# Gated hybrid block: two attention branches, a convolution and spatial gating

A Trainium2 kernel in Tile, and a series of changes to it. Each change is traced through the code, then its result is given.

The kernel normalises 256 tokens of width 2048, runs four gated branches and sums their projections in `merged`, then applies an output projection, a residual add and a final norm. Weights arrive in the order of `weight_plan()` through three `st` slots and are split by ScalarE and VectorE into `hi` and `lo` parts in `sp` (the last four blocks' `hi` parts in `wh`), so that TensorE can form float32-like products in PSUM. Branch stages are queued with `later` and issued by `tick`, so a stage's code is placed between later projections. Large intermediates share slots by tag: 8 KiB tiles under `t8`, 16 KiB tiles under `y` and `m16`, and matmul outputs under `mm` and `a2`. Tile orders every reader behind its writer and every reuse of a slot behind the old tile's last reader.

## The inputs

The reference program's inputs, by name, type and shape:

~~~text
x: float32 [1, 256, 2048]
norm_g: float32 [1, 2048]
w_in: float32 [1, 2048, 18432]
conv_w: float32 [1, 31, 1024]
conv_b: float32 [1, 1024]
conv_ln_g: float32 [1, 1024]
conv_ln_b: float32 [1, 1024]
sgu_ln_g: float32 [1, 1024]
sgu_ln_b: float32 [1, 1024]
sgu_w: float32 [1, 8, 128, 128]
sgu_b: float32 [1, 8, 128]
w_branch: float32 [1, 4, 1024, 2048]
w_gate: float32 [1, 2048, 8192]
b_gate: float32 [1, 8192]
w_out: float32 [1, 2048, 2048]
final_g: float32 [2048]
~~~

## The kernel

This version passes the check below.

~~~python
from contextlib import ExitStack
import numpy as np
import concourse.bass as bass
import concourse.tile as tile
from concourse import mybir
from concourse._compat import with_exitstack
F32 = mybir.dt.float32
F32R = mybir.dt.float32r
AF = mybir.ActivationFunctionType
ALU = mybir.AluOpType
AX = mybir.AxisListType
P = 128
S = 256
D = 2048
KD = D // P
BW = 1024
KB = BW // P
NH = 8
TAPS = 31
EPS = 1e-6
SCALE = 128 ** -0.5
NEG = -1.0e30
SPLIT_AHEAD = 300
CONV_BEHIND = 100
OFF = dict(a_q=0, a_k=1024, a_v=2048, a_g=3072, b_a=4096, b_b=5120, b_g=6144,
           c_u=7168, c_v=8192, c_g=9216, d_q=10240, d_k=13312, d_v=16384, d_g=17408)
BRANCH = dict(a=0, b=1, c=2, d=3)
def weight_plan():
    plan = []
    def t(name, i):
        plan.append(("in", OFF[name] // P + i))
    def n(name):
        for c in range(2):
            for q in range(4):
                plan.append(("inN", OFF[name] // 512 + c, q))
    def gate(b):
        for c in range(4):
            for q in range(4):
                plan.append(("gateN", BRANCH[b] * 4 + c, q))
            for q in range(2):
                plan.append(("brN", BRANCH[b], c, q))
    n("d_v")
    for i in range(8):
        t("b_a", i)
        t("b_b", i)
    for h in range(0, NH, 2):
        t("d_g", h)
        t("d_g", h + 1)
        for hh in (h, h + 1):
            for g in range(3):
                t("d_q", 8 * g + hh)
                t("d_k", 8 * g + hh)
    gate("d")
    for i in range(8):
        t("b_g", i)
    gate("b")
    n("a_v")
    for h in range(0, NH, 2):
        t("a_g", h)
        t("a_g", h + 1)
        for hh in (h, h + 1):
            t("a_q", hh)
            t("a_k", hh)
    gate("a")
    n("c_v")
    for i in range(8):
        t("c_u", i)
        t("c_g", i)
    gate("c")
    for c in range(4):
        for q in range(4):
            plan.append(("out", c, q))
    return plan
C_ID, C_TRI, C_ONE, C_NEGM, C_SEL = 0, 128, 256, 384, 768
C_N = 784
V_NG, V_CW, V_CB, V_LG, V_LB = 0, 16, 264, 272, 280
V_N = 288
@with_exitstack
def hybrid_block(ctx: ExitStack, tc, w, x, xT, vec, bg, cst, dmask, sgu_wT, sgu_lg, sgu_lb, sgu_b, final_g, out):
    nc = tc.nc
    V, A, T = nc.vector, nc.scalar, nc.tensor
    cp = ctx.enter_context(tc.tile_pool(name="cst", bufs=1))
    big = ctx.enter_context(tc.tile_pool(name="big", bufs=1))
    y_p = ctx.enter_context(tc.tile_pool(name="y", bufs=1))
    t8_p = ctx.enter_context(tc.tile_pool(name="t8", bufs=4))
    st_p = ctx.enter_context(tc.tile_pool(name="st", bufs=3))
    sp_p = ctx.enter_context(tc.tile_pool(name="sp", bufs=5))
    ev_p = ctx.enter_context(tc.tile_pool(name="ev", bufs=2))
    qk_p = ctx.enter_context(tc.tile_pool(name="qk", bufs=5))
    sc_p = ctx.enter_context(tc.tile_pool(name="sc", bufs=3))
    sm_p = ctx.enter_context(tc.tile_pool(name="sm", bufs=4))
    gt_p = ctx.enter_context(tc.tile_pool(name="gt", bufs=2))
    ps_mm = ctx.enter_context(tc.tile_pool(name="psm", bufs=2, space=bass.MemoryType.PSUM))
    ps_2 = ctx.enter_context(tc.tile_pool(name="ps2", bufs=1, space=bass.MemoryType.PSUM))
    ps_s = ctx.enter_context(tc.tile_pool(name="pss", bufs=2, space=bass.MemoryType.PSUM))
    plan = weight_plan()
    pos = [0]
    def load_weights(expect, pieces=1, between=None):
        i = pos[0]
        assert plan[i] == expect, (plan[i], expect)
        pos[0] += 1
        st = st_p.tile([P, 2048], F32, tag="st", name="st")
        n = 2048 // pieces
        for c in range(pieces):
            nc.sync.dma_start(st[:, c * n:(c + 1) * n], w[i][:, c * n:(c + 1) * n])
            if between is not None:
                between(c)
        return st
    def split(hi, lo, src):
        A.activation(hi, src, AF.Copy)
        V.tensor_sub(lo, src, hi.bitcast(F32))
    def next_weights(expect, his=None, los=None):
        st = load_weights(expect)
        res = []
        for c in range(2):
            hi = his[c] if his else sp_p.tile([P, 1024], F32R, tag="hi", name="hi")[:]
            lo = los[c] if los else sp_p.tile([P, 1024], F32R, tag="lo", name="lo")[:]
            with tc.high_priority(SPLIT_AHEAD):
                split(hi, lo, st[:, c * 1024:(c + 1) * 1024])
            res.append((hi, lo))
        return res
    pending = []
    def later(n, fn):
        pending.append([n, fn])
    def tick():
        due = []
        for e in list(pending):
            e[0] -= 1
            if e[0] <= 0:
                pending.remove(e)
                due.append(e[1])
        for fn in due:
            fn()
    def flush():
        while pending:
            tick()
    vec_sb = cp.tile([P, V_N], F32, name="vec_sb")
    nc.scalar.dma_start(vec_sb[:, 0:V_CW], vec[:, 0:V_CW])
    cst_sb = cp.tile([P, C_N], F32, name="cst_sb")
    warm = sm_p.tile([P, 2], F32, tag="rc", bufs=1, name="warm")
    nc.gpsimd.memset(warm[:], 1.0)
    A.activation(warm[:], warm[:], AF.Copy)
    ident = cst_sb[:, C_ID:C_ID + P]
    tri = cst_sb[:, C_TRI:C_TRI + P]
    ones = cst_sb[:, C_ONE:C_ONE + P]
    negm = cst_sb[:, C_NEGM:C_NEGM + 384]
    def rsqrt(dst, src, n, shape):
        w = shape[1]
        sc = ev_p.tile([P, 2, w], F32, tag="bt" if w == S else f"rs{w}", name="rs")
        vp, sq = sc[:, 0, :], sc[:, 1, :]
        V.tensor_scalar(vp, src, 1.0 / n, EPS, op0=ALU.mult, op1=ALU.add)
        A.activation(sq, vp, AF.Sqrt)
        V.reciprocal(dst, sq)
        if shape[1] == 1:
            V.scalar_tensor_tensor(sq, dst, vp, dst, op0=ALU.mult, op1=ALU.mult)
        else:
            V.tensor_mul(sq, dst, dst)
            V.tensor_mul(sq, sq, vp)
        V.tensor_scalar(sq, sq, -0.5, 1.5, op0=ALU.mult, op1=ALU.add)
        V.tensor_mul(dst, dst, sq)
    xt = big.tile([P, KD, S], F32, tag="m16", name="xt")
    xuh = y_p.tile([P, KD, S], F32R, tag="y", name="xuh")
    xul = [t8_p.tile([P, KB, S], F32R, tag="t8", name=f"xul{i}") for i in range(2)]
    xhl = big.tile([P, KD, 2 * S], F32R, tag="xhl", name="xhl")
    rstd = sm_p.tile([P, S], F32, tag="mean", bufs=1, name="rstd")
    rstd_n = cp.tile([P, 2], F32, name="rstd_n")
    def load_x(k, n):
        nc.sync.dma_start(xt[:, k:k + n, :], xT[:, k:k + n, :])
    def norm_g(k):
        return vec_sb[:, V_NG + k:V_NG + k + 1]
    def split_x(k):
        A.activation(xuh[:, k, :], xt[:, k, :], AF.Copy, scale=norm_g(k))
        V.scalar_tensor_tensor(xul[k // 8][:, k % 8, :], xt[:, k, :], norm_g(k), xuh[:, k, :].bitcast(F32),
                               op0=ALU.mult, op1=ALU.subtract)
    def make_h():
        nc.sync.dma_start(cst_sb[:], cst)
        red = ev_p.tile([P, 2, S], F32, tag="bt", name="red")
        rd2 = ev_p.tile([P, 2, S], F32, tag="bt", name="rd2")
        for q in range(4):
            part = gt_p.tile([P, 4, S], F32, tag="gt", name="xsq")[:]
            A.activation(part, xt[:, 4 * q:4 * q + 4, :], AF.Square)
            V.tensor_reduce((red if q < 2 else rd2)[:, q % 2, :], part.rearrange("p k t -> p t k"),
                            axis=AX.X, op=ALU.add)
        V.tensor_add(red[:], red[:], rd2[:])
        pp = ps_2.tile([P, 2, 512], F32, tag="a2", name="pp")
        pst, psn = pp[:, 0, :], pp[:, 1, :]
        T.matmul(pst[:, :S], ones, red[:, 0, :], start=True, stop=False)
        T.matmul(pst[:, :S], ones, red[:, 1, :], start=False, stop=True)
        rsqrt(rstd[:], pst[:, :S], float(D), [P, S])
        for q in range(4):
            for k in range(4 * q, 4 * q + 4):
                V.scalar_tensor_tensor(xt[:, k, :], xt[:, k, :], norm_g(k), rstd[:], op0=ALU.mult, op1=ALU.mult)
            ks = slice(4 * q, 4 * q + 4)
            split(xhl[:, ks, 0:S], xhl[:, ks, S:2 * S], xt[:, ks, :])
        for b in range(2):
            T.matmul(psn[:, b:b + 1], rstd[0:1, b * P:(b + 1) * P], ones[0:1, 0:1], start=True, stop=True)
        V.tensor_copy(rstd_n[:], psn[:, 0:2])
    def mm_t(ps, j, weights, rhs, nk):
        for k in range(nk):
            hi, lo = weights[k // 8]
            o = (k % 8) * P
            def full(start, stop):
                T.matmul(ps[:, j, :], hi[:, o:o + P], rhs[:, k, :], start=start, stop=stop)
            def half():
                T.matmul(ps[:, j, 0:S], lo[:, o:o + P], rhs[:, k, 0:S], start=False, stop=False)
            if k < nk - 1:
                full(k == 0, False)
                half()
            else:
                half()
                full(False, True)
    def unit_t(e0, e1):
        ps = ps_mm.tile([P, 2, 512], F32, tag="mm", name="ps")
        mm_t(ps, 0, next_weights(e0), xhl, KD)
        mm_t(ps, 1, next_weights(e1), xhl, KD)
        tick()
        return ps
    def evac(ps, dst):
        bt = ev_p.tile([P, 2, S], F32, tag="bt", name="bt")
        A.activation(bt[:], ps[:, :, S:2 * S], AF.Copy)
        V.tensor_add(dst, ps[:, :, 0:S], bt[:])
    def ft(name, i):
        return ("in", OFF[name] // P + i)
    def proj_t(e0, e1):
        ps = unit_t(e0, e1)
        dst = qk_p.tile([P, 2, S], F32, tag="qk", name="dst")
        evac(ps, dst[:])
        return dst
    def mm_n(ps, weights, k0, lh, first, last, tbs=(0, 1)):
        for kk in range(4):
            hi, lo = weights[kk // 2]
            o = (kk % 2) * 512
            for tb in tbs:
                st = first and kk == 0
                sp = last and kk == 3
                T.matmul(ps[:, tb, :], lh(k0 + kk, 0, tb), hi[:, o:o + 512], start=st, stop=False)
                T.matmul(ps[:, tb, :], lh(k0 + kk, 0, tb), lo[:, o:o + 512], start=False, stop=False)
                T.matmul(ps[:, tb, :], lh(k0 + kk, 1, tb), hi[:, o:o + 512], start=False, stop=sp)
    def x_lh(k, part, tb):
        return xhl[:, k, part * S + tb * P:part * S + (tb + 1) * P]
    def xu_lh(k, part, tb):
        t = xul[k // 8][:, k % 8, :] if part else xuh[:, k, :]
        return t[:, tb * P:(tb + 1) * P]
    def first_weights(q, expect):
        if q == 0:
            st = load_weights(expect, 4, lambda c: load_x(2 * c, 2) if c < 2 else None)
        elif q == 1:
            st = load_weights(expect, 2, lambda c: load_x(4 + 4 * c, 4))
        else:
            st = load_weights(expect, 1, lambda c: load_x(12, 4) if q == 2 else None)
        n = 512 if q == 0 else 1024
        res = []
        for c in range(2):
            hi = sp_p.tile([P, 1024], F32R, tag="hi", name="hi")[:]
            lo = sp_p.tile([P, 1024], F32R, tag="lo", name="lo")[:]
            for o in range(0, 1024, n):
                for k in range(n // 512):
                    split_x(4 * q + 2 * c + o // 512 + k)
                split(hi[:, o:o + n], lo[:, o:o + n], st[:, c * 1024 + o:c * 1024 + o + n])
            res.append((hi, lo))
        return res
    def proj_n(name, c, step=None, first=False):
        ps = ps_mm.tile([P, 2, 512], F32, tag="mm", name="psn")
        for q in range(4):
            e = ("inN", OFF[name] // 512 + c, q)
            wts = first_weights(q, e) if first and c == 0 else next_weights(e)
            mm_n(ps, wts, 4 * q, xu_lh if first else x_lh, q == 0, q == 3)
            if q % 2:
                tick()
            if step is not None:
                step()
        if first and c == 0:
            make_h()
        return ps
    def proj_v(name, step=None, first=False):
        v = t8_p.tile([P, 2, BW], F32, tag="t8", name="v")
        for c in range(2):
            ps = proj_n(name, c, step=step, first=first)
            for tb in range(2):
                A.activation(v[:, tb, c * 512:(c + 1) * 512], ps[:, tb, :], AF.Copy,
                             scale=rstd_n[:, tb:tb + 1] if first else 1.0)
        return v
    def new_y():
        return y_p.tile([P, KB, 2 * S], F32R, tag="y", name="y")
    def put_y(y, i, n, src):
        A.activation(y[:, i:i + n, 0:S], src, AF.Copy)
        V.tensor_sub(y[:, i:i + n, S:2 * S], src, y[:, i:i + n, 0:S].bitcast(F32))
    bgr = cp.tile([P, 512], F32R, name="bgr")
    sel = cp.tile([P, 16], F32R, name="sel")
    def gate_bias():
        b = gt_p.tile([P, 512], F32, tag="gt", name="bg_sb")
        nc.gpsimd.dma_start(b[:], bg)
        A.activation(sel[:], cst_sb[:, C_SEL:C_SEL + 16], AF.Copy)
        A.activation(bgr[:], b[:], AF.Copy)
        V.tensor_sub(bgr[32:64, :], b[32:64, :], bgr[32:64, :].bitcast(F32))
    def gate_proj(b, y, first=False, sink=None, step=None):
        bi = BRANCH[b]
        def y_lh(k, part, tb):
            return y[:, k, part * S + tb * P:part * S + (tb + 1) * P]
        for c in range(4):
            g = bi * 4 + c
            ps = ps_mm.tile([P, 2, 512], F32, tag="mm", name="psg")
            for tb in range(2):
                T.matmul(ps[:, tb, :], sel[:, g:g + 1].to_broadcast([P, P]), bgr[:], start=True, stop=False)
            for q in range(4):
                mm_n(ps, next_weights(("gateN", g, q)), 4 * q, x_lh, False, q == 3)
                if q % 2:
                    tick()
            gt = gt_p.tile([P, 2, 512], F32, tag="gt", name="gt")
            A.activation(gt[:], ps[:], AF.Sigmoid)
            psy = ps_2.tile([P, 2, 512], F32, tag="a2", name="psy")
            for q in range(2):
                mm_n(psy, next_weights(("brN", bi, c, q)), 4 * q, y_lh, q == 0, q == 1)
            tick()
            m = merged[:, :, c * 512:(c + 1) * 512]
            if first:
                V.tensor_mul(m, psy[:], gt[:])
            else:
                V.tensor_mul(gt[:], psy[:], gt[:])
                V.tensor_add(m, m, gt[:])
            if sink is not None:
                later(1, lambda c=c: sink(c))
            if step is not None:
                step()
    vd = proj_v("d_v", first=True)
    nc.gpsimd.dma_start(vec_sb[:, V_CW:], vec[:, V_CW:])
    dm = big.tile([P, KD, S], F32, tag="m16", name="dm")
    dmv = dm[:].rearrange("p a b -> p (a b)")
    nc.gpsimd.dma_start(dmv[:, 0:1152], dmask)
    glu = t8_p.tile([P, KB, S], F32, tag="t8", name="glu")
    cv = t8_p.tile([P, KB, S], F32, tag="t8", name="cv")
    taps = [(i, lag) for i in range(8) for lag in range(TAPS)]
    def conv(n):
        for _ in range(min(n, len(taps))):
            i, lag = taps.pop(0)
            t = V_CW + i * TAPS + TAPS - 1 - lag
            wc = vec_sb[:, t:t + 1]
            dst, src = cv[:, i, lag:S], glu[:, i, 0:S - lag]
            with tc.high_priority(-CONV_BEHIND):
                if lag == 0:
                    V.tensor_scalar(dst, src, wc, vec_sb[:, V_CB + i:V_CB + i + 1], op0=ALU.mult, op1=ALU.add)
                else:
                    V.scalar_tensor_tensor(dst, src, wc, dst, op0=ALU.mult, op1=ALU.add)
    for i in range(8):
        ab = proj_t(ft("b_a", i), ft("b_b", i))
        A.activation(ab[:, 1, :], ab[:, 1, :], AF.Sigmoid)
        V.tensor_mul(glu[:, i, :], ab[:, 0, :], ab[:, 1, :])
    yd = new_y()
    def d_head(h, sg):
        e0 = sc_p.tile([P, 3, P], F32, tag="e0", bufs=1, name="e0")
        e1 = sc_p.tile([P, 3, S], F32, tag="e1", bufs=1, name="e1")
        sm = sm_p.tile([P, 16], F32, tag="sm", name="sm")
        def scores(g, qk, qs):
            s = ps_s.tile([P, 512], F32, tag="s", name="s")
            T.matmul(s[:, 0:P], qk[:, 0, 0:P], qk[:, 1, 0:P], start=True, stop=True)
            qh, ql, kh, kl = qs[0][:, 0, P:S], qs[1][:, 0, P:S], qs[0][:, 1, :], qs[1][:, 1, :]
            T.matmul(s[:, P:P + S], qh, kh, start=True, stop=False)
            T.matmul(s[:, P:P + S], qh, kl, start=False, stop=False)
            T.matmul(s[:, P:P + S], ql, kh, start=False, stop=True)
            V.tensor_tensor_reduce(e0[:, g, :], s[:, 0:P], dmv[:, g * P:(g + 1) * P], 1.0, -3.0e38,
                                   op0=ALU.add, op1=ALU.max, accum_out=sm[:, g:g + 1])
            V.tensor_tensor_reduce(e1[:, g, :], s[:, P:P + S], dmv[:, 384 + g * S:384 + (g + 1) * S], 1.0, -3.0e38,
                                   op0=ALU.add, op1=ALU.max, accum_out=sm[:, 3 + g:4 + g])
            if g == 2:
                softmax()
        def softmax():
            V.tensor_reduce(sm[:, 6:8], sm[:, 0:6].rearrange("p (b g) -> p b g", b=2), axis=AX.X, op=ALU.max)
            V.tensor_scalar(sm[:, 8:10], sm[:, 6:8], -SCALE, None, op0=ALU.mult)
            for b, e in enumerate((e0, e1)):
                A.activation(e[:], e[:], AF.Exp, bias=sm[:, 8 + b:9 + b], scale=SCALE, accum_out=sm[:, 10 + b:11 + b])
            V.reciprocal(sm[:, 12:14], sm[:, 10:12])
            for b, e in enumerate((e0, e1)):
                V.tensor_add(e[:, 0, :], e[:, 0, :], e[:, 1, :])
                V.tensor_add(e[:, 0, :], e[:, 0, :], e[:, 2, :])
                V.tensor_scalar(e[:, 0, :], e[:, 0, :], sm[:, 12 + b:13 + b], None, op0=ALU.mult)
            later(1, transpose)
        def transpose():
            pT = sc_p.tile([P, 384], F32, tag="pT", bufs=1, name="pT")
            po = ps_2.tile([P, 2, 512], F32, tag="a2", name="po")
            pp, o = po[:, 0, :], po[:, 1, :]
            T.transpose(pp[:, 0:P], e0[:, 0, :], ident)
            T.transpose(pp[:, P:2 * P], e1[:, 0, 0:P], ident)
            T.transpose(pp[:, 2 * P:3 * P], e1[:, 0, P:S], ident)
            A.activation(pT[:], pp[:, 0:384], AF.Copy)
            later(1, lambda: values(pT, o))
        def values(pT, o):
            T.matmul(o[:, 0:S], vd[:, 0, h * P:(h + 1) * P], pT[:, 0:S], start=True, stop=False)
            T.matmul(o[:, P:S], vd[:, 1, h * P:(h + 1) * P], pT[:, S:384], start=False, stop=True)
            V.tensor_mul(sg[:, h % 2, :], o[:, 0:S], sg[:, h % 2, :])
            if h % 2:
                put_y(yd, h - 1, 2, sg[:])
        for g in range(3):
            qk = proj_t(ft("d_q", 8 * g + h), ft("d_k", 8 * g + h))
            conv(9)
            qs = [sc_p.tile([P, 2, S], F32R, tag=t, bufs=1, name=t) for t in ("e3", "e4")]
            split(qs[0][:], qs[1][:], qk[:])
            later(1, lambda g=g, qk=qk, qs=qs: scores(g, qk, qs))
    for h0 in range(0, NH, 2):
        sg = proj_t(ft("d_g", h0), ft("d_g", h0 + 1))
        A.activation(sg[:], sg[:], AF.Silu)
        conv(9)
        d_head(h0, sg)
        d_head(h0 + 1, sg)
    def chan_sum(src):
        red = ev_p.tile([P, 2, S], F32, tag="bt", name="red")
        V.tensor_reduce(red[:, 0, :], src.rearrange("p c t -> p t c"), axis=AX.X, op=ALU.add)
        ps = ps_2.tile([P, 2, 512], F32, tag="a2", name="pcs")
        T.matmul(ps[:, 0, 0:S], ones, red[:, 0, :], start=True, stop=True)
        return ps[:, 0, :]
    def bc8(ap):
        return ap.unsqueeze(1).to_broadcast([P, KB, S])
    def conv_norm():
        pm = chan_sum(cv[:])
        mean = sm_p.tile([P, S], F32, tag="mean", bufs=1, name="mean")
        A.activation(mean[:], pm[:, 0:S], AF.Copy, scale=1.0 / BW)
        V.tensor_sub(cv[:], cv[:], bc8(mean[:]))
        csq = t8_p.tile([P, KB, S], F32, tag="t8", name="csq")
        A.activation(csq[:], cv[:], AF.Square)
        pv = chan_sum(csq[:])
        rsqrt(mean[:], pv[:, 0:S], float(BW), [P, S])
        V.tensor_mul(cv[:], cv[:], bc8(mean[:]))
        for i in range(8):
            A.activation(cv[:, i, :], cv[:, i, :], AF.Silu, bias=vec_sb[:, V_LB + i:V_LB + i + 1],
                         scale=vec_sb[:, V_LG + i:V_LG + i + 1])
    conv_norm()
    flush()
    gate_bias()
    merged = big.tile([P, 2, D], F32, tag="m16", name="merged")
    gate_proj("d", yd, first=True)
    yb = new_y()
    for i in range(0, 8, 2):
        bg = proj_t(ft("b_g", i), ft("b_g", i + 1))
        A.activation(bg[:], bg[:], AF.Silu)
        V.tensor_mul(bg[:], bg[:], cv[:, i:i + 2, :])
        put_y(yb, i, 2, bg[:])
    flush()
    gate_proj("b", yb)
    one_r = sc_p.tile([P, 2 * P], F32R, tag="e0", bufs=1, name="one_r")
    A.activation(one_r[:], cst_sb[:, C_TRI:C_ONE + P], AF.Copy)
    tri_r, ones_r = one_r[:, 0:P], one_r[:, P:2 * P]
    va = proj_v("a_v", step=None)
    ya = new_y()
    def a_pair(h0):
        sg = proj_t(ft("a_g", h0), ft("a_g", h0 + 1))
        A.activation(sg[:], sg[:], AF.Silu)
        zm = sc_p.tile([P, 2, 384], F32, tag="e1", bufs=1, name="zm")
        sph = sc_p.tile([P, 2, 384], F32R, tag="e3", bufs=1, name="sph")
        spl = sc_p.tile([P, 2, 384], F32R, tag="e4", bufs=1, name="spl")
        sp = sc_p.tile([P, 2, 384], F32, tag="e2", bufs=1, name="sp")
        def scores(j, qk):
            z = ps_s.tile([P, 512], F32, tag="s", name="z")
            T.matmul(z[:, 0:S], qk[:, 1, 0:P], qk[:, 0, :], start=True, stop=True)
            T.matmul(z[:, S:384], qk[:, 1, P:S], qk[:, 0, P:S], start=True, stop=True)
            V.scalar_tensor_tensor(zm[:, j, :], z[:, 0:384], SCALE, negm, op0=ALU.mult, op1=ALU.add)
            if j:
                A.activation(sp[:], zm[:], AF.Abs)
                A.activation(sp[:], sp[:], AF.Exp, scale=-1.0)
                A.activation(sp[:], sp[:], AF.Ln, bias=1.0)
                V.scalar_tensor_tensor(sp[:], zm[:], 0.0, sp[:], op0=ALU.max, op1=ALU.add)
                split(sph[:], spl[:], sp[:])
                later(1, sums)
        def sums():
            cc = ps_2.tile([P, 2, 512], F32, tag="a2", name="cc")
            for j in range(2):
                c = cc[:, j, :]
                T.matmul(c[:, 0:384], tri_r, sph[:, j, :], start=True, stop=False)
                T.matmul(c[:, P:S], ones_r, sph[:, j, S:384], start=False, stop=False)
                T.matmul(c[:, P:S], ones_r, spl[:, j, S:384], start=False, stop=False)
                T.matmul(c[:, 0:384], tri_r, spl[:, j, :], start=False, stop=True)
                V.tensor_sub(zm[:, j, :], zm[:, j, :], c[:, 0:384])
            A.activation(zm[:], zm[:], AF.Exp)
            later(1, lambda: values(cc[:, 0, :]))
        def values(o):
            for j in range(2):
                h = h0 + j
                T.matmul(o[:, j * S:(j + 1) * S], va[:, 0, h * P:(h + 1) * P], zm[:, j, 0:S],
                         start=True, stop=False)
                T.matmul(o[:, j * S + P:(j + 1) * S], va[:, 1, h * P:(h + 1) * P], zm[:, j, S:384],
                         start=False, stop=True)
            V.tensor_mul(sg[:], o.rearrange("p (j t) -> p j t", j=2), sg[:])
            put_y(ya, h0, 2, sg[:])
        for j in range(2):
            qk = proj_t(ft("a_q", h0 + j), ft("a_k", h0 + j))
            later(1, lambda j=j, qk=qk: scores(j, qk))
    for h0 in range(0, NH, 2):
        a_pair(h0)
    flush()
    gate_proj("a", ya)
    swb = t8_p.tile([P, 2, NH, P], F32, tag="t8", name="swb")
    nc.gpsimd.dma_start(swb[:, 0], sgu_wT)
    nc.gpsimd.dma_start(swb[:, 1], sgu_b.unsqueeze(0).to_broadcast([P, NH, P]))
    lgb = t8_p.tile([P, 2, BW], F32, tag="t8", name="lgb")
    nc.gpsimd.dma_start(lgb[:, 0], sgu_lg.to_broadcast([P, BW]))
    nc.gpsimd.dma_start(lgb[:, 1], sgu_lb.to_broadcast([P, BW]))
    nc.gpsimd.affine_select(swb[:, 0], swb[:, 0], pattern=[[0, NH], [1, P]], compare_op=ALU.is_ge, fill=0.0,
                            base=0, channel_multiplier=-1)
    vc = t8_p.tile([P, 2, BW], F32, tag="t8", name="vc")
    for c in range(2):
        ps = proj_n("c_v", c)
        for tb in range(2):
            A.activation(vc[:, tb, c * 512:(c + 1) * 512], ps[:, tb, :], AF.Gelu_apprx_tanh)
    mv = sm_p.tile([P, 2, 2], F32, tag="mv", bufs=1, name="mv")
    bst = sm_p.tile([P, 2, 2, 6], F32, tag="bst", bufs=1, name="bst")
    rc = sm_p.tile([P, 2], F32, tag="rc", bufs=1, name="rc")
    for tb in range(2):
        for c in range(2):
            V.bn_stats(bst[:, tb, c, :], vc[:, tb, c * 512:(c + 1) * 512])
        V.bn_aggr(mv[:, tb, :], bst[:, tb, :, :])
    rsqrt(rc[:], mv[:, :, 1], 1.0, [P, 2])
    for tb in range(2):
        V.tensor_scalar(vc[:, tb, :], vc[:, tb, :], mv[:, tb, 0:1], rc[:, tb:tb + 1],
                        op0=ALU.subtract, op1=ALU.mult)
        V.tensor_mul(vc[:, tb, :], vc[:, tb, :], lgb[:, 0, :])
        V.tensor_add(vc[:, tb, :], vc[:, tb, :], lgb[:, 1, :])
    yc = new_y()
    def c_mix(i, ug):
        pz = ps_s.tile([P, 512], F32, tag="s", name="pz")
        for tb in range(2):
            T.matmul(pz[:, tb * P:(tb + 1) * P], vc[:, tb, i * P:(i + 1) * P], swb[:, 0, i, :], start=True, stop=True)
        zt = ev_p.tile([P, 2, P], F32, tag="bt", name="zt")
        V.tensor_add(zt[:], pz[:, 0:S].rearrange("p (b t) -> p b t", b=2),
                     swb[:, 1, i, :].unsqueeze(1).to_broadcast([P, 2, P]))
        V.tensor_mul(ug[:, 0, :], ug[:, 0, :], zt[:].rearrange("p b t -> p (b t)"))
        V.tensor_mul(ug[:, 0, :], ug[:, 0, :], ug[:, 1, :])
        put_y(yc, i, 1, ug[:, 0:1, :])
    for i in range(8):
        ug = proj_t(ft("c_u", i), ft("c_g", i))
        A.activation(ug[:, 0, :], ug[:, 0, :], AF.Gelu_apprx_tanh)
        A.activation(ug[:, 1, :], ug[:, 1, :], AF.Silu)
        later(2, lambda i=i, ug=ug: c_mix(i, ug))
    flush()
    mh = [t8_p.tile([P, KB, S], F32R, tag="t8", name=f"mh{i}") for i in range(2)]
    ml = [t8_p.tile([P, KB, S], F32R, tag="t8", name=f"ml{i}") for i in range(2)]
    def sink(c):
        pt = ps_mm.tile([P, 4, S], F32, tag="mm", name="pt")
        for f in range(4):
            for tb in range(2):
                o = c * 512 + f * P
                T.transpose(pt[:, f, tb * P:(tb + 1) * P], merged[:, tb, o:o + P], ident)
        ks = slice(4 * (c % 2), 4 * (c % 2) + 4)
        A.activation(mh[c // 2][:, ks, :], pt[:], AF.Copy)
        V.tensor_sub(ml[c // 2][:, ks, :], pt[:], mh[c // 2][:, ks, :].bitcast(F32))
    gate_proj("c", yc, sink=sink)
    flush()
    fg = y_p.tile([P, D], F32, tag="y", name="fg")
    nc.gpsimd.dma_start(fg[:], final_g.to_broadcast([P, D]))
    r = big.tile([P, 2, D], F32, tag="m16", name="r")
    ss = sm_p.tile([P, 2, 4], F32, tag="ss", bufs=1, name="ss")
    def m_lh(k, part, tb):
        return (ml if part else mh)[k // 8][:, k % 8, tb * P:(tb + 1) * P]
    sq1 = sm_p.tile([P, 2], F32, tag="rc", bufs=1, name="sq1")
    A.activation(sq1[:], ones[:, 0:2], AF.Sqrt)
    wh = big.tile([P, 4, 2, 1024], F32R, tag="xhl", name="wh")
    def finish(c, ps, tb):
        cs = slice(c * 512, (c + 1) * 512)
        xr = qk_p.tile([P, 512], F32, tag="qk", name="xr")
        nc.gpsimd.dma_start(xr[:], x[tb * P:(tb + 1) * P, cs])
        V.tensor_add(xr[:], ps[:, tb, :], xr[:])
        sq = ev_p.tile([P, 512], F32, tag="bt", name="sq")
        A.activation(sq[:], xr[:], AF.Square, accum_out=ss[:, tb, c:c + 1])
        V.tensor_mul(r[:, tb, cs], xr[:], fg[:, cs])
    def store(tb):
        sr = sm_p.tile([P, 1], F32, tag="sr", bufs=2, name="sr")
        V.tensor_reduce(sr[:], ss[:, tb, :], axis=AX.X, op=ALU.add)
        rf = sm_p.tile([P, 1], F32, tag="rf", bufs=2, name="rf")
        rsqrt(rf[:], sr[:], float(D), [P, 1])
        for c in range(4):
            cs = slice(c * 512, (c + 1) * 512)
            if c == 3:
                A.activation(r[:, tb, cs], r[:, tb, cs], AF.Copy, scale=rf[:])
            else:
                V.tensor_scalar(r[:, tb, cs], r[:, tb, cs], rf[:], None, op0=ALU.mult)
            (nc.scalar if c % 2 else nc.sync).dma_start(out[tb * P:(tb + 1) * P, cs], r[:, tb, cs])
    for c in range(3):
        ps = ps_mm.tile([P, 2, 512], F32, tag="mm", name="pso")
        for q in range(4):
            mm_n(ps, next_weights(("out", c, q)), 4 * q, m_lh, q == 0, q == 3)
        for tb in range(2):
            finish(c, ps, tb)
    wts = []
    for q in range(4):
        wts.append(next_weights(("out", 3, q), his=[wh[:, q, 0, :], wh[:, q, 1, :]],
                                los=[sp_p.tile([P, 1024], F32R, tag="hi", name="wl")[:] for _ in range(2)] if q < 2 else None))
    for tb in range(2):
        ps = ps_mm.tile([P, 2, 512], F32, tag="mm", name="pso")
        for q in range(4):
            mm_n(ps, wts[q], 4 * q, m_lh, q == 0, q == 3, tbs=(tb,))
        finish(3, ps, tb)
        store(tb)
    assert pos[0] == len(plan)
def _layouts(i):
    f = np.float32
    w_in, w_gate, w_br, w_out = (np.asarray(i[n])[0] for n in ("w_in", "w_gate", "w_branch", "w_out"))
    plan = weight_plan()
    w = np.empty((len(plan), P, 2048), f)
    for n, e in enumerate(plan):
        if e[0] == "in":
            m = w_in
            w[n] = m[:, e[1] * P:(e[1] + 1) * P].reshape(KD, P, P).transpose(1, 0, 2).reshape(P, 2048)
        else:
            m = {"inN": w_in, "gateN": w_gate, "out": w_out}[e[0]] if e[0] != "brN" else w_br[e[1]]
            c, q = e[-2:]
            m = m[q * 512:(q + 1) * 512, c * 512:(c + 1) * 512]
            w[n] = m.reshape(4, P, 512).transpose(1, 0, 2).reshape(P, 2048)
    x = np.ascontiguousarray(np.asarray(i["x"])[0])
    xT = np.ascontiguousarray(x.T.reshape(KD, P, S).transpose(1, 0, 2))
    def col(a, n):
        return np.asarray(a).reshape(n, P).T
    vec = np.concatenate([
        col(i["norm_g"], 16),
        np.asarray(i["conv_w"])[0].reshape(TAPS, KB, P).transpose(2, 1, 0).reshape(P, KB * TAPS),
        col(i["conv_b"], 8), col(i["conv_ln_g"], 8), col(i["conv_ln_b"], 8)], axis=1).astype(f, copy=False)
    r = np.arange(P)
    s, q = r[:, None], np.arange(S)[None, :]
    negm = np.concatenate([np.where(s < q, 0.0, NEG), np.where(s + P < q[:, P:], 0.0, NEG)], axis=1)
    sel = (r[:, None] == np.arange(16)) | (r[:, None] == np.arange(16) + 32)
    cst = np.concatenate([np.eye(P), r[:, None] >= r[None, :], np.ones((P, P)), negm, sel], axis=1).astype(f)
    bg = np.zeros((P, 512), f)
    bg[0:16] = bg[32:48] = np.asarray(i["b_gate"])[0].reshape(16, 512)
    dm = []
    for t0, n in ((0, P), (P, S)):
        rel = (r[:, None] + t0) - np.arange(n)[None, :]
        for window, dil in ((128, 1), (512, 4), (2048, 16)):
            dm.append(np.where((rel >= 0) & (rel <= window) & (rel % dil == 0), 0.0, NEG))
    dmask = np.concatenate(dm, axis=1).astype(f)
    return dict(
        w=w, x=x, xT=xT, vec=np.ascontiguousarray(vec), bg=bg, cst=np.ascontiguousarray(cst), dmask=dmask,
        sgu_wT=np.ascontiguousarray(np.asarray(i["sgu_w"])[0].transpose(2, 0, 1)),
        sgu_lg=np.asarray(i["sgu_ln_g"]).reshape(1, BW), sgu_lb=np.asarray(i["sgu_ln_b"]).reshape(1, BW),
        sgu_b=np.asarray(i["sgu_b"])[0], final_g=np.asarray(i["final_g"]).reshape(1, D))
def kernel(**inputs):
    import concourse.bacc as _bacc
    from concourse.bass_utils import run_bass_kernel_spmd as _run
    nc = _bacc.Bacc("TRN2", target_bir_lowering=False, num_devices=1)
    arrays, args = {}, []
    for name, a in _layouts(inputs).items():
        a = np.ascontiguousarray(a)
        arrays[f"in_{name}_dram"] = a
        args.append(nc.dram_tensor(f"in_{name}_dram", a.shape, mybir.dt.from_np(a.dtype), kind="ExternalInput").ap())
    args.append(nc.dram_tensor("out_0_dram", (S, D), F32, kind="ExternalOutput").ap())
    with tile.TileContext(nc, schedule_with_timeline_sim=True) as tc:
        hybrid_block(tc, *args)
    r = _run(nc, [arrays], core_ids=[0])
    return r.results[0]["out_0_dram"].reshape(1, S, D)
~~~

## The check

Each version is built for the chip and then run in the instruction-level simulator with its race detector on. The run must end, and the outputs must be finite and agree with the reference within bounds. A version can fail by a data race (a PSUM bank conflict among them), a semaphore race, a deadlock, NaN or inf, wrong values, a read of memory that it has not written, or a refusal by the build. The simulator fills memory that was never written with NaN and refuses most reads of bytes that still belong to an earlier tile. Tile gives a tile its slot at its first write; tiles of one tag take their slots in the order in which the code first writes them, while other ready work may be reordered; a deadlock over slots is found when the kernel is built.

## Change 1, to the kernel above

This one passes the check and is taken as given; a later change starts from it.

~~~diff
--- before.py
+++ after.py
@@ -86,9 +86,10 @@
     st_p = ctx.enter_context(tc.tile_pool(name="st", bufs=3))
     sp_p = ctx.enter_context(tc.tile_pool(name="sp", bufs=5))
     ev_p = ctx.enter_context(tc.tile_pool(name="ev", bufs=2))
-    qk_p = ctx.enter_context(tc.tile_pool(name="qk", bufs=5))
+    qk_p = ctx.enter_context(tc.tile_pool(name="qk", bufs=6))
     sc_p = ctx.enter_context(tc.tile_pool(name="sc", bufs=3))
     sm_p = ctx.enter_context(tc.tile_pool(name="sm", bufs=4))
+    wl_p = ctx.enter_context(tc.tile_pool(name="wl", bufs=1))
     gt_p = ctx.enter_context(tc.tile_pool(name="gt", bufs=2))
     ps_mm = ctx.enter_context(tc.tile_pool(name="psm", bufs=2, space=bass.MemoryType.PSUM))
     ps_2 = ctx.enter_context(tc.tile_pool(name="ps2", bufs=1, space=bass.MemoryType.PSUM))
~~~

## Change 2, to the kernel above

~~~diff
--- before.py
+++ after.py
@@ -82,7 +82,7 @@
     cp = ctx.enter_context(tc.tile_pool(name="cst", bufs=1))
     big = ctx.enter_context(tc.tile_pool(name="big", bufs=1))
     y_p = ctx.enter_context(tc.tile_pool(name="y", bufs=1))
-    t8_p = ctx.enter_context(tc.tile_pool(name="t8", bufs=4))
+    t8_p = ctx.enter_context(tc.tile_pool(name="t8", bufs=3))
     st_p = ctx.enter_context(tc.tile_pool(name="st", bufs=3))
     sp_p = ctx.enter_context(tc.tile_pool(name="sp", bufs=5))
     ev_p = ctx.enter_context(tc.tile_pool(name="ev", bufs=2))
~~~

The change lowers the `t8` pool from four slots to three and leaves every tile of that tag as it was. Two things are to be checked: whether `csq` in `conv_norm` can get a slot given the lifetimes of `vd`, `glu` and `cv`, and whether the `mh` and `ml` tiles written by `sink` can all get slots before their readers in the output projection.

When `csq` is reached, `vd`, `glu` and `cv` hold all three slots. `conv(9)` is called 24 + 4 = 28 times, 252 turns for 8 × 31 = 248 taps, so every read of `glu` precedes `conv_norm()`. `csq` is squared from `cv` after `V.tensor_sub(cv[:], cv[:], bc8(mean[:]))`, which needs every tap done. `glu` is dead by then, and `csq` gets its slot.

The sinks first write `mh[0]`, `ml[0]`, `mh[1]`, `ml[1]`, in that order. The first three take the three slots. The output projection reads all of them through `m_lh`, so none is released before it.

In `sink(2)` the `V.tensor_sub` into `ml[1]` therefore waits for a slot, and its source `pt` keeps one of the two `mm` slots. `sink(3)` writes the other half of `ml[1]`, and its `pt` keeps the second. The first `pso` needs an `mm` slot, so no output matmul starts. Without those reads no `t8` slot comes free for `ml[1]`, and the circle is closed: the build deadlocks.

Verdict: it deadlocks.

Result: the version deadlocked.

~~~text
DeadlockException: Deadlock detected!
Tile xr_11329 (needed by I-11330, InstDMACopy from kernel.py::557) is waiting for a slot of tag 'qk' of pool 'qk' (bufs=5); all of that tag's slots are held by xr_11025, xr_11031, xr_11174, xr_11180, xr_11323.
Tile ml1_9988 (needed by I-10728, InstTensorTensor from kernel.py::542) is waiting for a slot of tag 't8' of pool 't8' (bufs=3); all of that tag's slots are held by mh0_9985, mh1_9986, ml0_9987.
Tile st_11072 (needed by I-11073, InstDMACopy from kernel.py::105) is waiting for a slot of tag 'st' (without tag= or offset=, a tile's tag is its name) of pool 'st' (bufs=3); all of that tag's slots are held by st_10957, st_10991, st_11038.
[cut]
~~~

## Change 3, on top of change 1

~~~diff
--- before.py
+++ after.py
@@ -82,7 +82,7 @@
     cp = ctx.enter_context(tc.tile_pool(name="cst", bufs=1))
     big = ctx.enter_context(tc.tile_pool(name="big", bufs=1))
     y_p = ctx.enter_context(tc.tile_pool(name="y", bufs=1))
-    t8_p = ctx.enter_context(tc.tile_pool(name="t8", bufs=4))
+    t8_p = ctx.enter_context(tc.tile_pool(name="t8", bufs=3))
     st_p = ctx.enter_context(tc.tile_pool(name="st", bufs=3))
     sp_p = ctx.enter_context(tc.tile_pool(name="sp", bufs=5))
     ev_p = ctx.enter_context(tc.tile_pool(name="ev", bufs=2))
@@ -178,7 +178,9 @@
         red = ev_p.tile([P, 2, S], F32, tag="bt", name="red")
         rd2 = ev_p.tile([P, 2, S], F32, tag="bt", name="rd2")
         for q in range(4):
-            part = gt_p.tile([P, 4, S], F32, tag="gt", name="xsq")[:]
+            if q % 2 == 0:
+                xsq = t8_p.tile([P, KB, S], F32, tag="t8", name="xsq")
+            part = xsq[:, 4 * (q % 2):4 * (q % 2) + 4, :]
             A.activation(part, xt[:, 4 * q:4 * q + 4, :], AF.Square)
             V.tensor_reduce((red if q < 2 else rd2)[:, q % 2, :], part.rearrange("p k t -> p t k"),
                             axis=AX.X, op=ALU.add)
@@ -530,7 +532,7 @@
         A.activation(ug[:, 1, :], ug[:, 1, :], AF.Silu)
         later(2, lambda i=i, ug=ug: c_mix(i, ug))
     flush()
-    mh = [t8_p.tile([P, KB, S], F32R, tag="t8", name=f"mh{i}") for i in range(2)]
+    mh = y_p.tile([P, KD, S], F32R, tag="y", name="mh")
     ml = [t8_p.tile([P, KB, S], F32R, tag="t8", name=f"ml{i}") for i in range(2)]
     def sink(c):
         pt = ps_mm.tile([P, 4, S], F32, tag="mm", name="pt")
@@ -538,20 +540,24 @@
             for tb in range(2):
                 o = c * 512 + f * P
                 T.transpose(pt[:, f, tb * P:(tb + 1) * P], merged[:, tb, o:o + P], ident)
-        ks = slice(4 * (c % 2), 4 * (c % 2) + 4)
-        A.activation(mh[c // 2][:, ks, :], pt[:], AF.Copy)
-        V.tensor_sub(ml[c // 2][:, ks, :], pt[:], mh[c // 2][:, ks, :].bitcast(F32))
+        ks = slice(4 * c, 4 * c + 4)
+        A.activation(mh[:, ks, :], pt[:], AF.Copy)
+        kl = 4 * (c % 2)
+        V.tensor_sub(ml[c // 2][:, kl:kl + 4, :], pt[:], mh[:, ks, :].bitcast(F32))
     gate_proj("c", yc, sink=sink)
     flush()
-    fg = y_p.tile([P, D], F32, tag="y", name="fg")
+    fg = t8_p.tile([P, D], F32, tag="t8", name="fg")
     nc.gpsimd.dma_start(fg[:], final_g.to_broadcast([P, D]))
     r = big.tile([P, 2, D], F32, tag="m16", name="r")
     ss = sm_p.tile([P, 2, 4], F32, tag="ss", bufs=1, name="ss")
     def m_lh(k, part, tb):
-        return (ml if part else mh)[k // 8][:, k % 8, tb * P:(tb + 1) * P]
+        t = mh if part == 0 else ml[k // 8]
+        k = k if part == 0 else k % 8
+        return t[:, k, tb * P:(tb + 1) * P]
     sq1 = sm_p.tile([P, 2], F32, tag="rc", bufs=1, name="sq1")
     A.activation(sq1[:], ones[:, 0:2], AF.Sqrt)
     wh = big.tile([P, 4, 2, 1024], F32R, tag="xhl", name="wh")
+    wl = wl_p.tile([P, 2, 2, 1024], F32R, name="wl")
     def finish(c, ps, tb):
         cs = slice(c * 512, (c + 1) * 512)
         xr = qk_p.tile([P, 512], F32, tag="qk", name="xr")
@@ -581,7 +587,7 @@
     wts = []
     for q in range(4):
         wts.append(next_weights(("out", 3, q), his=[wh[:, q, 0, :], wh[:, q, 1, :]],
-                                los=[sp_p.tile([P, 1024], F32R, tag="hi", name="wl")[:] for _ in range(2)] if q < 2 else None))
+                                los=[wl[:, q, 0, :], wl[:, q, 1, :]] if q < 2 else None))
     for tb in range(2):
         ps = ps_mm.tile([P, 2, 512], F32, tag="mm", name="pso")
         for q in range(4):
~~~

The change cuts `t8` to three slots, moves `xsq` and `fg` into it, puts `mh` under tag `y`, and holds the low weights of two of the last four blocks in a new tile `wl`. Two things are to be checked: whether `mh`, first written in `sink`, can get the `y` slot while `gate_proj` works through `yc`, and whether all pools, with `wl` added, fit in a partition of SBUF.

`yc` holds the only `y` slot, and `gate_proj("c", yc, sink=sink)` reads it in all four trips. `sink(0)`, issued in trip 1, holds an `mm` slot with `pt` until `A.activation(mh[:, ks, :], pt[:], AF.Copy)`, which waits for `yc`. `sink(1)`, in trip 2, pins the second. Trip 3's `psg` has no slot, its `gateN` weights fill the five `hi` slots, and the `brN` weights behind them never get a `hi` slot, so `yc` is never released. That is a slot deadlock, but scheduling, which finds it, runs only when the `TileContext` exits.

The pools open and close inside `hybrid_block`, before that exit, so space is settled first. `wl` takes 2 × 2 × 1024 × 4 bytes, 16 KiB. Through `wl_p` the pools take 6.3 + 48 + 16 + 24 + 24 + 40 + 4.1 + 12 + 15 + 1.6 + 16, about 207 KiB of the 208 usable. `gt_p` comes next and, even without `xsq`, needs two 4 KiB slots. About 1 KiB remains, so the build refuses `gt`.

Verdict: the build refuses it.

Result: the version was refused by the build.

~~~text
ValueError: Not enough space for pool "gt" with 8 kb per partition, max_allocated=0 in MemoryType.SB. There was 0.875 kb per partition left
  Pool allocated at kernel.py:93
  line 649, in kernel: hybrid_block(tc, *args)
~~~

## Change 4, to the kernel above

~~~diff
--- before.py
+++ after.py
@@ -177,7 +177,9 @@
         red = ev_p.tile([P, 2, S], F32, tag="bt", name="red")
         rd2 = ev_p.tile([P, 2, S], F32, tag="bt", name="rd2")
         for q in range(4):
-            part = gt_p.tile([P, 4, S], F32, tag="gt", name="xsq")[:]
+            if q % 2 == 0:
+                xsq = t8_p.tile([P, KB, S], F32, tag="t8", name="xsq")
+            part = xsq[:, 4 * (q % 2):4 * (q % 2) + 4, :]
             A.activation(part, xt[:, 4 * q:4 * q + 4, :], AF.Square)
             V.tensor_reduce((red if q < 2 else rd2)[:, q % 2, :], part.rearrange("p k t -> p t k"),
                             axis=AX.X, op=ALU.add)
~~~

The change makes `make_h` square `xt` into two `t8` tiles named `xsq`, each filled in two halves, in place of four `gt` tiles. Two things are to be checked: whether both `xsq` tiles can get `t8` slots while `xul` is live and `v` has yet to be written, and whether each `part` slice covers the four blocks that its `tensor_reduce` sums.

The first `t8` writes come in this order: `xul0`, `xul1`, the two `xsq` tiles, then `v`. `xu_lh` reads both `xul` tiles for `c` = 0 and `c` = 1, so they stay live and the `xsq` tiles take the third and fourth slots. `v` is the fifth, first written by the ScalarE copy that follows `make_h()`. The first `xsq` is read only by the `tensor_reduce` of `q` = 0 and 1, which needs `xt` and `red` and nothing from `v`. Its slot therefore comes free and `v` takes it; no wait leads back. An `xsq` tile is 8 × 256 × 4 = 8 KiB, the size the slots already have.

A tile is taken at `q` = 0 and at `q` = 2, and the odd `q` keeps the one before it. `4 * (q % 2)` gives blocks 0 to 3, then 4 to 7. In each trip `AF.Square` fills the `[P, 4, S]` slice from `xt[:, 4 * q:4 * q + 4, :]`, and the reduce sums the same `part`. The four results in `red` and `rd2` cover all 16 blocks once.

Verdict: it passes the check.

Result: the version passed the check.
